# A change to a kernel

A Trainium2 kernel in raw Bass. Each change is traced through the code before it is run; then its result is given, and at the end why.

## The inputs

From the reference program:

~~~python
D_MODEL = 2048
BATCH = 1
SEQ = 256
DEPTH = 1
N_META = 16
D_ATTN = D_MODEL // 2
N_HEADS_SB = 16
HEAD_DIM_SB = D_ATTN // N_HEADS_SB
D_POOL = D_MODEL // 4
POOL_WINDOWS = (2, 4, 8, 16)
N_POOL_GROUPS = len(POOL_WINDOWS)
POOL_GROUP_DIM = D_POOL // N_POOL_GROUPS
D_CONV = D_MODEL // 4
CONV_WIDTH = 31
D_MIX = D_ATTN + D_POOL + D_CONV
D_IN_PROJ = 3 * D_ATTN + D_POOL + 2 * D_CONV
D_FF = ((8 * D_MODEL + 3 * 256 - 1) // (3 * 256)) * 256
BLOCK_Q = 128
EPS = 1e-6
kernel_name = "hybrid_stickbreak_pool_conformer_trunk"
_drawn_inputs = setup_inputs
def setup_inputs(seed: int = 0) -> dict:
    key = jax.random.key(seed)
    ks = jax.random.split(key, 20)
    f32 = jnp.float32
    def nrm(k, shape, scale):
        return jax.random.normal(k, shape, f32) * scale
    def gain(k, shape):
        return 1.0 + 0.05 * jax.random.normal(k, shape, f32)
    return {
        "x": nrm(ks[0], (BATCH, SEQ, D_MODEL), 1.0),
        "meta_tokens": nrm(ks[1], (N_META, D_MODEL), 1.0),
        "pre_mix_g": gain(ks[2], (DEPTH, D_MODEL)),
        "w_in": nrm(ks[3], (DEPTH, D_MODEL, D_IN_PROJ), D_MODEL ** -0.5),
        "w_pool": nrm(ks[4], (DEPTH, N_POOL_GROUPS, POOL_GROUP_DIM, POOL_GROUP_DIM), POOL_GROUP_DIM ** -0.5),
        "pool_scale": gain(ks[5], (DEPTH, D_POOL)),
        "w_dw": nrm(ks[6], (DEPTH, CONV_WIDTH, D_CONV), CONV_WIDTH ** -0.5),
        "b_dw": nrm(ks[7], (DEPTH, D_CONV), 0.02),
        "conv_ln_g": gain(ks[8], (DEPTH, D_CONV)),
        "conv_ln_b": nrm(ks[9], (DEPTH, D_CONV), 0.02),
        "w_pw": nrm(ks[10], (DEPTH, D_CONV, D_CONV), D_CONV ** -0.5),
        "mix_out_g": gain(ks[11], (DEPTH, D_MIX)),
        "w_out": nrm(ks[12], (DEPTH, D_MIX, D_MODEL), D_MIX ** -0.5),
        "post_mix_g": gain(ks[13], (DEPTH, D_MODEL)),
        "pre_ffn_g": gain(ks[14], (DEPTH, D_MODEL)),
        "w_gate": nrm(ks[15], (DEPTH, D_MODEL, D_FF), D_MODEL ** -0.5),
        "w_up": nrm(ks[16], (DEPTH, D_MODEL, D_FF), D_MODEL ** -0.5),
        "w_down": nrm(ks[17], (DEPTH, D_FF, D_MODEL), D_FF ** -0.5),
        "post_ffn_g": gain(ks[18], (DEPTH, D_MODEL)),
    }
def setup_inputs(seed=0):
    import zlib
    import numpy as np
    out = dict(_drawn_inputs(seed))
    spreads = {}
    factors = {'pool_scale': 2.684, 'b_dw': 3.513, 'conv_ln_b': 7.02}
    for name, (base, spread) in spreads.items():
        noise = np.random.default_rng([zlib.crc32(name.encode()), seed]).standard_normal(out[name].shape)
        drawn = base * np.exp(spread * noise) if base else spread * noise
        out[name] = __import__('jax').numpy.asarray(drawn.astype(out[name].dtype))
    for name, factor in factors.items():
        out[name] = (out[name] * factor).astype(out[name].dtype)
    return out
~~~

## The kernel

This version passes the check below. Parts that the changes do not touch are left out, as marked.

~~~python
from contextlib import ExitStack
import concourse.bass as bass
from concourse import mybir
F32 = mybir.dt.float32
F32R = mybir.dt.float32r
ALU = mybir.AluOpType
ACT = mybir.ActivationFunctionType
AX = mybir.AxisListType
P = 128
EPS = 1e-6
NEG = -1e30
WSLOTS = 4
CK = 4
BLK = 256
DCOLS = 512
LAG = 3
WARM_LOAD, WARM_SUM, WARM_ROWS, WARM_FFN = 5, 2, 10, 23
def build_trunk(nc, x, meta, pre_mix_g, w_in, w_pool, pool_scale, w_dw, b_dw, conv_ln_g, conv_ln_b, w_pw,
                mix_out_g, w_out, post_mix_g, pre_ffn_g, w_gate, w_up, w_down, post_ffn_g, out):
    _, SEQ, D = x.shape
    META = meta.shape[0]
    TOK = META + SEQ
    NQ = SEQ // P
    KT = D // P
    TAPS, DC = w_dw.shape[1], w_dw.shape[2]
    NPG, PG = w_pool.shape[1], w_pool.shape[2]
    DP = NPG * PG
    DA = D - DP - DC
    DH = 64
    FF = w_gate.shape[2]
    FT = FF // P
    CT = DC // P
    PT = DP // P
    KPAD = 3 * P
    GROUPS = DA // BLK
    HPG = BLK // DH
    assert NQ == 2 and P < TOK - P and TOK <= KPAD and PG == P
    Q_CONV = 0
    Q_POOL = Q_CONV + 4 * CK
    Q_ATT = Q_POOL + 2 * CK
    PER_G = 3 * CK
    Q_OUT = Q_ATT + GROUPS * PER_G
    FIRST = 5
    NOB = D // BLK
    Q_FFN = Q_OUT + NOB * CK
    NFB = FF // BLK
    Q_DOWN = Q_FFN + 2 * CK * NFB
    DN = D // DCOLS
    DCH = FT
    SC = (Q_ATT + PER_G)
    C_POOL, C_A, C_GATE = 3 * DA, 3 * DA + DP, 3 * DA + DP + DC
    def pair_at(n):
        g, h = n // HPG, n % HPG
        if g == GROUPS - 1:
            return Q_OUT + 1 + 4 * (h // 2)
        return SC + PER_G * g + 1 + 4 * (h // 2)
    NH = GROUPS * HPG
    PAIRS = NH // 2
    PAIR_AT = {pair_at(n): n // 2 for n in range(0, NH, 2)}
    SUMS, VALUES, NEAR = 3, 4, 2
    VT_AT = {SC + PER_G * g - 1: g for g in range(GROUPS)}
    Q_TAPS = Q_POOL + CK
    TAP_FROM = 3 * CK
    POOL_AT = Q_POOL + 2 * CK + LAG + 1
    TAP_ORDER = [(w, t) for pair in range(CT // 2) for w in range(TAPS) for t in (2 * pair, 2 * pair + 1)]
    TAPS_AT, n_taps = {}, 0
    for q in range(TAP_FROM, SC + PER_G + 4):
        many = 0 if q in (POOL_AT, POOL_AT + 1, pair_at(2) + SUMS + NEAR - 1) else 1 if q - NEAR in PAIR_AT else 2 if q + 1 - SUMS - NEAR in PAIR_AT else 4
        TAPS_AT[q] = range(n_taps, min(n_taps + many, len(TAP_ORDER)))
        n_taps = TAPS_AT[q].stop
    assert n_taps == len(TAP_ORDER)
    VEC_AT = CK
    HALF, QUART = D // 2, D // 4
    MSEG = P // META
    XBANKS = 6
    PE_MIX = Q_POOL + 12
    PE_SSP = Q_POOL + 16
    PE_LNM = Q_TAPS + TAPS - 1
    PE_LNV = PE_LNM + 4
    PE_PW = PE_LNV + 9
    PE_SSC = PE_PW + 6
    PE_SSA = Q_OUT + 13
    X_AGAIN = Q_OUT + 14
    OUT_K = KT // 2
    SIDE_G = DN_OUT = D // DCOLS
    OUT_G = 2 * DN_OUT
    OC = OUT_K // 2
    KT0 = {True: DA // P, False: 0}
    pool_bank = [0, 5]
    OUT_PIECES = [[slice(0, D // 2), slice(D // 2, D)],
                  [slice(0, D // 2), slice(D // 2, 3 * D // 4), slice(3 * D // 4, 7 * D // 8), slice(7 * D // 8, D)]]
    LAST = 4
    WIDE = 2 * DCOLS
    DW = D // WIDE
    NFG = FF // DCOLS
    NG = NFG + DW
    SEVEN_F, SEVEN_U = (0, 1, 2, 3), (11, 12, 13, 14, 15, 16, 17, 18, 19)
    SUM_AT = {4: 11, 10: 12, 12: 13, 18: 14, 22: 15, 24: 16, 28: 17, 32: 18, 36: 19}
    SUM_NO = {d: i for i, d in enumerate(SUM_AT.values())}
    F_SUM_AT = {10: 0, 12: 1, 13: 2, 14: 3}
    WITH_SPARE, WITH_SLOTS = range(1, 10), range(1, 9)
    ROUND = ["PPPPPPPP"] + ["PZPZPZZP" if g in WITH_SPARE else "PPZPZPZP" for g in range(1, NFG)] + ["PPPPZPPZPPZPPZPZPZPZPP", "PPPZPZPZPZPZPZPZPZPZPP"]
    BEGIN = [Q_FFN + KT * g for g in range(NFG)] + [Q_DOWN + FT * n for n in range(DW)]
    END = Q_DOWN + DW * FT
    def in_turn(g):
        sevens = list(SEVEN_F if g < NFG else SEVEN_U)[:ROUND[g].count("Z")]
        plain = sorted((d for d in range(len(ROUND[g])) if d not in sevens), key=lambda d: g < NFG or d not in SEVEN_U)
        return [(sevens if c == "Z" else plain).pop(0) for c in ROUND[g]]
    TURNS = [in_turn(g) for g in range(NG)]
    SEVENS = [(g, d) for g in range(NG) for d, c in zip(TURNS[g], ROUND[g]) if c == "Z"]
    SEVEN_NO = {gd: z for z, gd in enumerate(SEVENS)}
    SEVENS_TO = [sum(1 for k, _ in SEVENS if k <= g) for g in range(NG)]
    FOLD = [2 * ROUND[g].rindex("Z") + 1 if "Z" in ROUND[g] else -1 for g in range(NG)]
    QUARTERS = [(0, 0), (0, 1), (1, 0), (1, 1)]
    INNER_AT = 5
    FOLDS_F = len(QUARTERS) * (NFG - 1)
    assert DW == 2 and ROUND[NG - 1].endswith("P" * (LAST // 2)) and all(d in SUM_NO for d in SEVEN_U)
    def place_of(q):
        g = max(g for g in range(NG) if BEGIN[g] <= q)
        ch = q - BEGIN[g]
        return g, ch, TURNS[g][ch // 2]
    IN_PRODUCT = {BEGIN[g] + 3: g for g in WITH_SPARE}
    IN_FOLD = {BEGIN[g + 1] + 1: g for g in WITH_SPARE}
    BY_POOL = sorted([*IN_PRODUCT, *IN_FOLD])
    POOL_NO = {q: i for i, q in enumerate(BY_POOL)}
    def lo_by_dve(q):
        return q + 1 - sum(1 for a in BY_POOL if a <= q)
    def buffers_of(z):
        g, d = SEVENS[z]
        return (z - SEVENS_TO[g - 1] + 1) % 2 if g in WITH_SPARE else 0
    def before_in_buffers(z):
        return max((y for y in range(z) if buffers_of(y) == buffers_of(z)), default=None)
    RSLOTS = WSLOTS + 2
    RAW_AT, RAW_BEFORE, RAW_COUNT = {}, {}, {}
    last_in = {r: Q_FFN - WSLOTS + r for r in range(WSLOTS)}
    counts = {r: 16 * (Q_FFN // WSLOTS) if r < WSLOTS else 0 for r in range(RSLOTS)}
    for q in range(Q_FFN, END):
        if q % 2 == 0:
            last_in.update({r: last_in.get(r, -1) for r in range(WSLOTS, RSLOTS)})
            roomy = place_of(q)[0] in WITH_SLOTS
            at = min(range(0, RSLOTS if roomy else WSLOTS, 2), key=lambda r: last_in[r])
        r = at + q % 2
        counts[r] += 32 if place_of(q)[0] < NFG else 16
        RAW_AT[q], RAW_BEFORE[q], RAW_COUNT[q] = r, last_in[r], counts[r]
        last_in[r] = q
    assert Q_FFN % WSLOTS == 0
    def raw_at(q):
        return q % WSLOTS if q < Q_FFN else RAW_AT[q]
    def landed(q):
        return 16 * (q // WSLOTS + 1) if q < Q_FFN else RAW_COUNT[q]
    with ExitStack() as ctx:
        top = [(nc.sbuf_base + 63) // 64 * 64]
        def place(nbytes):
            at = top[0]
            top[0] += nbytes
            return at
        def sb_at(name, shape, dt, at):
            return nc.alloc_sbuf_tensor_at(name, shape, dt, offset=at)
        CE = CK * BLK
        CST = 640
        raw = sb_at("raw", [P, WSLOTS, CE], F32, place(4 * WSLOTS * CE))
        w_hi = sb_at("w_hi", [P, WSLOTS, CE], F32R, place(4 * WSLOTS * CE))
        w_lo = sb_at("w_lo", [P, WSLOTS, CE], F32R, place(4 * WSLOTS * CE))
        a_in = place(4 * KT * 2 * TOK)
        u = sb_at("u", [P, KT, 2, TOK], F32R, a_in)
        uf = sb_at("uf", [P, KT, 2, SEQ], F32R, a_in)
        gmix = sb_at("gmix", [P, D], F32, a_in + 4 * (KT * 2 * TOK - D))
        gbc = sb_at("gbc", [P, D], F32, a_in)
        a_acc, a_sums = a_in + 4 * D, a_in + 4 * D + 4 * NQ * WIDE
        f_acc = [sb_at("f_acc0", [P, NQ, WIDE], F32, a_acc), sb_at("f_acc1", [P, NQ, WIDE], F32, a_sums)]
        IN_U = (a_in + 8 * KT * TOK - a_sums) // (24 * P)
        sums_u = sb_at("sums_u", [P, IN_U, 3, 2, P], F32R, a_sums)
        rows_d = f_acc[0][:, 0, 0:2 * SEQ].rearrange("p (k t) -> p k t", k=2)
        sums_d = f_acc[0][:, 0, 2 * SEQ:2 * SEQ + 4 * P].rearrange("p (s t) -> p s t", s=4)
        a_xt = place(4 * KT * SEQ)
        ysb = sb_at("ysb", [P, NQ, D], F32, a_xt)
        tx = sb_at("tx", [P, 4, DCOLS], F32, a_xt)
        t_lo = sb_at("t_lo", [P, 4, DCOLS], F32R, a_xt)
        t_hi = sb_at("t_hi", [P, 4, DCOLS], F32R, a_xt + 16 * DCOLS)
        a_inner = top[0] + 4 * KT * SEQ + 4 * CST
        a_spare = a_inner + 4 * 4 * max(WITH_SPARE) * 2 * SEQ
        tx2 = sb_at("tx2", [P, 4, DCOLS], F32, a_spare)
        t_lo2 = sb_at("t_lo2", [P, 4, DCOLS], F32R, a_spare)
        t_hi2 = sb_at("t_hi2", [P, 4, DCOLS], F32R, a_spare + 16 * DCOLS)
        sums_of, hi_of, lo_of = (tx, tx2), (t_hi, t_hi2), (t_lo, t_lo2)
        raw_x = sb_at("raw_x", [P, 2, CE], F32, a_inner + 4 * 4 * max(WITH_SLOTS) * 2 * SEQ)
        def raw_of(q):
            r = raw_at(q)
            return raw[:, r, :] if r < WSLOTS else raw_x[:, r - WSLOTS, :]
        def raw_pair(q):
            r = raw_at(q)
            return raw[:, r:r + 2, :] if r < WSLOTS else raw_x[:, :, :]
        rows_u = tx[:, 0, :].rearrange("p (k t) -> p k t", k=2)
        sums_w = tx[:, 1, :].rearrange("p (s t) -> p s t", s=4)
        xs = sb_at("xs", [P, NQ, D], F32, a_xt)
        diag = xs[:, 0, 0:NQ * P].rearrange("p (m t) -> p m t", m=NQ)
        a_y = place(4 * KT * SEQ)
        h2rows = sb_at("h2rows", [P, NQ, D], F32, a_y)
        sums_f = sb_at("sums_f", [P, len(SEVEN_F), 4, 2, P], F32R, a_y)
        gated = [sb_at("gated0", [P, DCOLS], F32, a_in + 4 * KT * 2 * SEQ), sb_at("gated1", [P, DCOLS], F32, a_inner + 4 * FT * 2 * SEQ)]
        assert 4 * DCOLS <= 8 * KT * (TOK - SEQ)
        sums_y = sb_at("sums_y", [P, max(len(SEVEN_U) - IN_U, 1), 3, 2, P], F32R, a_y)
        assert 32 * P * len(SEVEN_F) <= 4 * KT * SEQ and 24 * P * (len(SEVEN_U) - IN_U) <= 4 * KT * SEQ
        side = sb_at("side", [P, KT * SEQ], F32, a_y)
        a_c = place(4 * CST)
        cst = sb_at("cst", [P, CST], F32, a_c)
        cst_r = sb_at("cst_r", [P, CST], F32R, a_c)
        a_ff = place(4 * FT * 2 * SEQ)
        place(4 * DCOLS)
        assert a_inner == a_ff and a_spare + 32 * DCOLS <= a_ff + 4 * FT * 2 * SEQ
        ffn = sb_at("ffn", [P, FT, 2, SEQ], F32R, a_ff)
        AR = (FT - KT) * 2 * SEQ
        arena = sb_at("arena", [P, AR], F32, a_ff + 4 * KT * 2 * SEQ)
        arena_r = sb_at("arena_r", [P, AR], F32R, a_ff + 4 * KT * 2 * SEQ)
        assert top[0] <= nc.sbuf_usable_end
        def carve(tensor, at, *dims):
            n = 1
            for d in dims:
                n *= d
            ap = tensor[:, at:at + n]
            if len(dims) == 2:
                ap = ap.rearrange("p (a b) -> p a b", a=dims[0])
            if len(dims) == 3:
                ap = ap.rearrange("p (a b c) -> p a b c", a=dims[0], b=dims[1])
            return ap, at + n
        ident, c = carve(cst, 0, P)
        ones, c = carve(cst, c, P)
        NV = 3 * KT + PT + 3 * CT
        NB = NV - KT
        vec, c = carve(cst, c, NV)
        dw, c = carve(cst, c, TAPS * CT)
        eps, c = carve(cst, c, 1)
        ss0, c = carve(cst, c, 3)
        ssx, c = carve(cst, c, NQ, 2)
        ident_r, _ = carve(cst_r, c, P)
        blk, c = carve(cst, c, P)
        r0, c = carve(cst, c, 3)
        ssd, c = carve(cst, c, NQ, DN)
        sst, c = carve(cst, c, NQ)
        rd, c = carve(cst, c, NQ)
        ra, c = carve(cst, c, NQ)
        ssy, c = carve(cst, c, NQ, DN)
        ssr, c = carve(cst, c, NQ)
        r1, c = carve(cst, c, NQ)
        ssh, c = carve(cst, c, NQ)
        r2c, c = carve(cst, c, NQ)
        assert c <= CST
        V_PRE, V_MIX, V_FFN = 0, KT, 2 * KT
        V_PS, V_BDW = 3 * KT, 3 * KT + PT
        V_LNG, V_LNB = V_BDW + CT, V_BDW + 2 * CT
        wpw, c = carve(side, 0, CT, DC)
        wpl, c = carve(side, c, NPG, PG)
        sq4, c = carve(side, c, CT, SEQ)
        xmt = sq4[:, 0, :].rearrange("p (k t) -> p k t", k=KT)
        xmg = sq4[:, 1, :].rearrange("p (k t) -> p k t", k=KT)
        acc_o, c = carve(side, c, SEQ)
        sq_o, c = carve(side, c, SEQ)
        assert c <= KT * SEQ
        GP = TAPS - 1
        SM = TOK - META + (TOK - P) + (TOK - 2 * P)
        S0, S1, S2 = 0, TOK - META, TOK - META + TOK - P
        glu, c = carve(arena, 0, CT, GP + TOK)
        xsm = arena[:, c:c + D // MSEG]
        cy, c = carve(arena, c, CT, SEQ)
        mf, c = carve(arena, c, CT, SEQ)
        mask, c = carve(arena, c, SM)
        negtri_r, _ = carve(arena_r, c, P)
        negtri, c = carve(arena, c, P)
        negones_r, _ = carve(arena_r, c, P)
# ... lines 270 to 305 left out
        ps = ctx.enter_context(nc.psum_tensor("ps", [P, 8, 512], F32))
        def sem(name):
            return ctx.enter_context(nc.semaphore(name))
# ... lines 309 to 347 left out
        t_made, t_hi_done, t_lo_done, t_used, s_step, s_hi, s_lo, x0_kept, x_step, fold_done, x_hi, x_lo, \
            ident_rounded, f_turned, h2_kept, h2_back0, h2_back1 = (sem(n) for n in ("t_made", "t_hi_done", "t_lo_done", "t_used", "s_step", "s_hi", "s_lo",
                                              "x0_kept", "x_step", "fold_done", "x_hi", "x_lo", "ident_rounded", "f_turned",
                                              "h2_kept", "h2_back0", "h2_back1"))
        h2_back = [h2_back0, h2_back1]
        def tiles(w):
            return w.rearrange("a (kt p) n -> p (a kt) n", p=P)
        win_v, wout_v, wg_v, wu_v, wd_v = tiles(w_in), tiles(w_out), tiles(w_gate), tiles(w_up), tiles(w_down)
        out_v = out.rearrange("a (m p) d -> p (a m) d", p=P)
        def acc_of(m, cols):
            n = cols.start // WIDE
            return f_acc[n][:, m, cols.start - n * WIDE:cols.stop - n * WIDE]
        def quarter(g, m, j):
            return ps[:, 4 * (g % 2) + 2 * j + m, :]
        def sevens_bank(g, k):
            return ps[:, 4 * ((g + 1) % 2) + k, :]
        def row_sum_of(g, d, s, h):
            if g < NFG:
                return sums_f[:, SEVEN_F.index(d), s, h, :]
            i = SUM_NO[d]
            return sums_u[:, i, s, h, :] if i < IN_U else sums_y[:, i - IN_U, s, h, :]
        def three_sums_of(d, h):
            i = SUM_NO[d]
            return sums_u[:, i, :, h, :] if i < IN_U else sums_y[:, i - IN_U, :, h, :]
        def turned_at(kt, m):
            if kt < CK:
                return ps[:, 4 + 2 * m + kt // 2, kt % 2 * P:(kt % 2 + 1) * P]
            return ps[:, 4 + kt % CK, m * P:(m + 1) * P]
        SCALED = ((1, 0, 12, 16), (2, 1, 6, 10), (3, 1, 10, 16))
# ... lines 377 to 500 left out
            def add_tiles(src, n):
                pool.tensor_tensor(sq4[:, 0:2, :], src[:, 0:2, :], src[:, 2:4, :], ALU.add).then_inc(tiles_added, 1)
                pool.wait_ge(tiles_added, 2 * n - 1)
                pool.tensor_tensor(sq4[:, 0, :], sq4[:, 0, :], sq4[:, 1, :], ALU.add).then_inc(tiles_added, 1)
# ... lines 505 to 522 left out
        def hi_view(ap):
            return ap.bitcast(F32)
        def x_turned(kt, lo=0, hi=SEQ):
            at = kt // XBANKS % 2 * SEQ
            return ps[:, 2 + kt % XBANKS, at + lo:at + hi]
        @block.scalar
        def _(act):
            def split_hi(q, slot, turn):
                act.wait_ge(raw_landed[raw_at(q)], landed(q))
                if not isinstance(q, int) or q >= WSLOTS:
                    act.wait_ge(chunks_used, q - WSLOTS + 1)
                act.activation(w_hi[:, slot, :], raw_of(q), ACT.Copy).then_inc(hi_done, 1)
            def split(q):
                split_hi(q, q % WSLOTS, q // WSLOTS)
            step = [0]
            def inv_rms(dst, src, n, done):
                act.activation(dst, src, ACT.Ln, bias=eps[0:dst.shape[0]], scale=1.0 / n).then_inc(log_step, 1)
                step[0] += 1
                act.wait_ge(log_step, step[0])
                act.activation(dst, dst, ACT.Exp, scale=-0.5).then_inc(done, 1)
# ... lines 543 to 561 left out
            def input_tiles(kts):
                for kt in kts:
                    act.wait_ge(u_made, kt + 1)
                    act.activation(u[:, kt, 0, META:TOK], x_turned(kt), ACT.Copy,
                                   scale=vec[:, V_PRE + kt:V_PRE + kt + 1]).then_inc(u_hi, 1)
# ... lines 567 to 589 left out
            def weights(pr):
                act.wait_ge(lw_done, pr + 1)
                act.activation(wt[:, pr % 2], wt[:, pr % 2], ACT.Exp).then_inc(wt_done, 1)
# ... lines 593 to 599 left out
            def y_squares(n, m):
                act.wait_ge(y_done, NQ * n + m + 1)
                if n or m:
                    act.wait_ge(y_sq, NQ * n + m)
                act.activation(h2rows[:, NQ - 1, D - DCOLS:D], ysb[:, m, n * DCOLS:(n + 1) * DCOLS], ACT.Square,
                               accum_out=ssy[:, m, n:n + 1]).then_inc(y_sq, 1)
# ... lines 606 to 713 left out
            def mixed_rms(m):
                act.wait_ge(ssr_done, m + 1)
                inv_rms(r1[:, m:m + 1], ssr[:, m:m + 1], D, r1_done)
            def first_input_hi(m, *kts):
                for kt in kts:
                    act.wait_ge(turned, CK * m + kt // 2 * 2 + 2)
                    act.activation(uf[:, kt, 0, m * P:(m + 1) * P], turned_at(kt, m), ACT.Copy,
                                   scale=vec[:, V_FFN + kt:V_FFN + kt + 1]).then_inc(h2_hi, 1)
            def input_hi(quad):
                for kt in range(quad * CK, (quad + 1) * CK):
                    act.wait_ge(turned, 2 * quad * CK + CK + kt % CK + 1)
                    act.activation(uf[:, kt, 0, :], ps[:, 4 + kt % CK, 0:SEQ], ACT.Copy,
                                   scale=vec[:, V_FFN + kt:V_FFN + kt + 1]).then_inc(h2_hi, 1)
            def row_squares(m):
                act.wait_ge(rows_done, 7 + m)
                act.activation(yg[:, m, :], h2rows[:, m, :], ACT.Square, accum_out=ssh[:, m:m + 1]).then_inc(h2_sq, 1)
# ... lines 730 to 753 left out
            def silu(b):
                for m in range(NQ):
                    if b:
                        act.wait_ge(fold_done, len(QUARTERS) * (b - 1) + m + 1)
                    else:
                        act.wait_ge(chunks_used, BEGIN[1])
                        act.wait_ge(r2c_done, 1)
                        act.wait_ge(h2_kept, 16 * NQ)
                    act.wait_ge(f_turned, b)
                    act.activation(gated[m][:, :], quarter(b, m, 0), ACT.Silu, scale=r2c[:, m:m + 1]).then_inc(silu_done, 1)
            def inner_hi(b):
                act.wait_ge(f_turned, b + 1)
                act.copy(ffn[:, 4 * b:4 * b + 4, 0, :],
                         ps[:, 4 * (b % 2) + 2:4 * (b % 2) + 4, :].rearrange("p b (c t) -> p (b c) t", c=2)).then_inc(f_hi, 1)
            def input_sums_hi(i):
                act.wait_ge(s_step, 5 * (i + 1))
                act.wait_ge(h2_kept, 16 * NQ)
                act.wait_ge(h2_sq, NQ)
                act.copy(sums_f[:, i, :, 0, :], sums_w).then_inc(s_hi, 2)
            def first_half_hi(q):
                slot = q % WSLOTS
                act.wait_ge(raw_landed[raw_at(q)], landed(q))
                act.wait_ge(chunks_used, q - WSLOTS + 1)
                act.copy(w_hi[:, slot, 0:DCOLS], raw_of(q)[:, 0:DCOLS]).then_inc(hi_done, 1)
            def weight_sums_hi(z):
                b = buffers_of(z)
                for h in range(2):
                    act.wait_ge(t_made, 3 * z + h + 2)
                    act.copy(hi_of[b][:, 2 * h:2 * h + 2, :], sums_of[b][:, 2 * h:2 * h + 2, :]).then_inc(t_hi_done, 1)
            def row_sums_hi(d):
                i = SUM_NO[d] + len(SEVEN_F)
                act.wait_ge(s_step, 5 * (i + 1))
                if (NFG, d) not in SEVEN_NO:
                    act.wait_ge(chunks_used, Q_DOWN + 2 * TURNS[NFG].index(d) + 1)
                act.copy(three_sums_of(d, 0), sums_d[:, 0:3, :]).then_inc(s_hi, 1)
                act.copy(ffn[:, 2 * d, 0, P:SEQ], sums_d[:, 3, :]).then_inc(s_hi, 1)
            def squares(g, m, j, k):
                if k:
                    act.wait_ge(dsq_done, k)
                c = 2 * (g - NFG) + j
                act.activation(tx[:, 0, :], quarter(g, m, j), ACT.Square,
                               accum_out=ssd[:, m, c:c + 1]).then_inc(dsq_done, 1)
            def first_block_kept(g):
                act.wait_ge(t_used, 4 * SEVENS_TO[g])
                x0 = tx[:, 0, :] if g < NFG else f_acc[g - NFG][:, 0, 0:DCOLS]
                act.copy(x0, sevens_bank(g, 0)).then_inc(x0_kept, 1)
            for q in range(Q_FFN + 10, END + 4):
                if q in IN_FOLD:
                    first_block_kept(IN_FOLD[q])
                if q < END:
                    g, ch, d = place_of(q)
                    z = SEVEN_NO.get((g, d))
                    if z is not None and ch % 2 == 0:
                        first_half_hi(q)
                    elif q in IN_PRODUCT:
                        if g > 1:
                            split(q)
                        silu(g - 1)
                        if g == 1:
                            split(q)
                        weight_sums_hi(z)
                    else:
                        split(q)
                        if z is not None:
                            weight_sums_hi(z)
                    if g == 0 and ch == 10:
                        row_squares(1)
                    if g == 0 and ch == 11:
                        act.wait_ge(h2_sq, NQ)
                        inv_rms(r2c, ssh, D, r2c_done)
                        act.preload_act_table_set("silu_and_others")
                    if 1 <= g <= NFG and ch == 3 and q not in IN_PRODUCT:
                        silu(g - 1)
                    if 1 <= g <= NFG and ch == INNER_AT:
                        inner_hi(g - 1)
                    if g == 0 and ch - 1 in F_SUM_AT:
                        input_sums_hi(F_SUM_AT[ch - 1])
                    if g == NFG and ch - 1 in SUM_AT:
                        row_sums_hi(SUM_AT[ch - 1])
                    if g == NFG and ch == 4:
                        act.preload_act_table_set("natural_log_exp_and_others")
                        act.wait_ge(chunks_used, Q_DOWN)
                        act.dma_start(gbc[:, :], post_ffn_g.to_broadcast([P, D])).then_inc(gbc_landed, 16)
                g, ch, d = place_of(q - 4)
                if ch == FOLD[g] and q not in IN_FOLD:
                    first_block_kept(g)
                if g == NFG and ch == FT - 1:
                    for k, (m, j) in enumerate(QUARTERS):
                        act.wait_ge(fold_done, FOLDS_F + k + 1)
                        squares(g, m, j, k)
            for k, (m, j) in enumerate(QUARTERS):
                if k < len(QUARTERS) - 1:
                    act.wait_ge(fold_done, FOLDS_F + len(QUARTERS) + k + 1)
                else:
                    act.wait_ge(half_made, len(QUARTERS))
                squares(NG - 1, m, j, len(QUARTERS) + k)
                if j == 1:
                    act.wait_ge(sst_done, m + 1)
                    inv_rms(rd[:, m:m + 1], sst[:, m:m + 1], D, rd_done)
        @block.vector
        def _(dve):
            def split_lo(q, slot):
                dve.wait_ge(hi_done, q + 1)
                dve.tensor_tensor(w_lo[:, slot, :], raw_of(q), hi_view(w_hi[:, slot, :]),
                                  ALU.subtract).then_inc(lo_done, 1)
            def split(q):
                split_lo(q, q % WSLOTS)
            for m in range(NQ):
                dve.wait_ge(x_landed[m], 16)
                dve.scalar_tensor_tensor(xs[:, m, 0:HALF], xr[:, m, 0:HALF], 1.0, xr[:, m, 0:HALF], ALU.mult, ALU.mult,
                                         accum_out=ssx[:, m, 0:1]).then_inc(ss_dve, 1)
                dve.wait_ge(ss_dve, 2 * m + 1)
                dve.wait_ge(ss_act, m + 2)
                dve.tensor_tensor(ss0[:, m:m + 1], ssx[:, m, 0:1], ssx[:, m, 1:2], ALU.add).then_inc(ss_dve, 1)
                dve.wait_ge(r0_done, m + 2)
                dve.wait_ge(const_ready, 1)
                dve.tensor_scalar(diag[:, m, :], ident, r0[:, m:m + 1], None, ALU.mult).then_inc(diag_made, 1)
            def input_tiles(kts):
                for kt in kts:
                    dve.wait_ge(u_hi, kt + 1)
                    dve.scalar_tensor_tensor(u[:, kt, 1, META:TOK], x_turned(kt), vec[:, V_PRE + kt:V_PRE + kt + 1],
                                             hi_view(u[:, kt, 0, META:TOK]), ALU.mult, ALU.subtract).then_inc(u_lo, 1)
            dve.wait_ge(half_hi, 1)
            dve.tensor_tensor(w_lo[:, 0, 0:DCOLS], raw[:, 0, 0:DCOLS], hi_view(w_hi[:, 0, 0:DCOLS]),
                              ALU.subtract).then_inc(half_lo, 1)
            input_tiles(range(0, 2))
            dve.wait_ge(hi_done, 1)
            dve.tensor_tensor(w_lo[:, 0, DCOLS:CE], raw[:, 0, DCOLS:CE], hi_view(w_hi[:, 0, DCOLS:CE]),
                              ALU.subtract).then_inc(lo_done, 1)
            input_tiles(range(2, 6))
            split(1)
            input_tiles(range(6, 10))
            split(2)
            input_tiles(range(10, 14))
            split(3)
            input_tiles(range(14, 16))
            mask2 = mask.rearrange("p (a t) -> p a t", a=1).to_broadcast([P, 2, SM])
            def masked(pr):
                dve.wait_ge(z_made, pr + 1)
                dve.tensor_tensor(zm, ps[:, 5:7, 0:SM], mask2, ALU.add).then_inc(zm_done, 1)
            def softplus(pr):
                dve.wait_ge(lg_done, pr + 1)
                dve.scalar_tensor_tensor(sp, zm, 0.0, lg, ALU.max, ALU.add).then_inc(sp_done, 1)
            def softplus_split(pr):
                dve.wait_ge(sp_done, pr + 1)
                dve.tensor_copy(sp_hi, sp).then_inc(sp_hi_done, 1)
                dve.wait_ge(sp_hi_done, pr + 1)
                dve.tensor_tensor(sp_lo, sp, hi_view(sp_hi), ALU.subtract).then_inc(sp_lo_done, 1)
            def log_weights(pr):
                dve.wait_ge(sum_made, pr + 1)
                if pr >= 2:
                    dve.wait_ge(o_made, pr - 1)
                dve.scalar_tensor_tensor(wt[:, pr % 2], ps[:, 5:7, 0:SM], 0.0, mask2,
                                         ALU.min, ALU.add).then_inc(lw_done, 1)
# ... lines 908 to 918 left out
            def both(r):
                return r.rearrange("p (a t) -> p a t", a=1).to_broadcast([P, 2, SEQ])
            def attn_part(n, m):
                cols = slice(n * DCOLS, (n + 1) * DCOLS)
                dve.wait_ge(part_kept, n + 1)
                dve.wait_ge(ra_done, 1)
                dve.scalar_tensor_tensor(ysb[:, m, cols], ps[:, 2 * ((n + 1) % 2) + m, :], ra[:, m:m + 1], ysb[:, m, cols],
                                         ALU.mult, ALU.add).then_inc(y_done, 1)
            def gained(n, m):
                cols = slice(n * DCOLS, (n + 1) * DCOLS)
                dve.wait_ge(y_done, NQ * n + m + 1)
                dve.tensor_tensor(yg[:, m, cols], ysb[:, m, cols], gmix[:, cols], ALU.mult).then_inc(yg_done, 1)
            def row_sum(m):
                dve.wait_ge(y_sq, NQ * (DN_OUT - 1) + m + 1)
                dve.tensor_reduce(ssr[:, m:m + 1], ssy[:, m, :], AX.X, ALU.add).then_inc(ssr_done, 1)
            def rows(m, n):
                cols = slice(n * DCOLS, (n + 1) * DCOLS)
                dve.wait_ge(r1_done, m + 1)
                dve.wait_ge(yg_done, NQ * n + m + 1)
                dve.scalar_tensor_tensor(h2rows[:, m, cols], yg[:, m, cols], r1[:, m:m + 1], xrow[:, m, cols],
                                         ALU.mult, ALU.add).then_inc(rows_done, 1)
            def first_input_lo(m, *kts):
                for kt in kts:
                    dve.wait_ge(h2_hi, CK * m + kt // 2 * 2 + 2)
                    cols = slice(m * P, (m + 1) * P)
                    dve.scalar_tensor_tensor(uf[:, kt, 1, cols], turned_at(kt, m), vec[:, V_FFN + kt:V_FFN + kt + 1],
                                             hi_view(uf[:, kt, 0, cols]), ALU.mult, ALU.subtract).then_inc(h2_lo, 1)
            def input_lo(*kts):
                for kt in kts:
                    dve.wait_ge(h2_hi, CK + kt + 1)
                    dve.scalar_tensor_tensor(uf[:, kt, 1, :], ps[:, 4 + kt % CK, 0:SEQ],
                                             vec[:, V_FFN + kt:V_FFN + kt + 1], hi_view(uf[:, kt, 0, :]),
                                             ALU.mult, ALU.subtract).then_inc(h2_lo, 1)
# ... lines 952 to 1075 left out
            def inner_product(b):
# ... lines 1077 to 1080 left out
                for m in range(NQ):
                    dve.wait_ge(silu_done, NQ * b + m + 1)
                    dve.wait_ge(r2c_done, 1)
                    if b:
                        dve.wait_ge(fold_done, len(QUARTERS) * (b - 1) + NQ + m + 1)
                        dve.wait_ge(f_turned, b)
                    dve.scalar_tensor_tensor(gated[m][:, :], quarter(b, m, 1), r2c[:, m:m + 1], gated[m][:, :],
                                             ALU.mult, ALU.mult).then_inc(p_done, 1)
            def inner_lo(b):
                dve.wait_ge(f_hi, b + 1)
                dve.tensor_tensor(ffn[:, 4 * b:4 * b + 4, 1, :],
                                  ps[:, 4 * (b % 2) + 2:4 * (b % 2) + 4, :].rearrange("p b (c t) -> p (b c) t", c=2),
                                  hi_view(ffn[:, 4 * b:4 * b + 4, 0, :]), ALU.subtract).then_inc(f_lo, 1)
            def first_half_lo(q):
                slot = q % WSLOTS
                dve.wait_ge(hi_done, q + 1)
                dve.tensor_tensor(w_lo[:, slot, 0:DCOLS], raw_of(q)[:, 0:DCOLS], hi_view(w_hi[:, slot, 0:DCOLS]),
                                  ALU.subtract).then_inc(lo_done, 1)
            def weight_sums(q, z):
                two_chunks = raw_pair(q - 1)
                b11, b12, b22 = (two_chunks[:, k, j * DCOLS:(j + 1) * DCOLS] for k, j in ((0, 0), (0, 1), (1, 1)))
                for k in range(2):
                    dve.wait_ge(raw_landed[raw_at(q - 1 + k)], landed(q - 1 + k))
                sums, y = sums_of[buffers_of(z)], before_in_buffers(z)
                if z <= 1:
                    dve.wait_ge(s_lo, 2 * len(SEVEN_F))
                if y is not None:
                    dve.wait_ge(t_used, 4 * y + 1)
                if y is not None and buffers_of(z) == 0:
                    dve.wait_ge(fold_done, len(QUARTERS) * max(min(SEVENS[z][0], NFG) - 1, 0))
                dve.tensor_tensor(sums[:, 0, :], b12, b11, ALU.add).then_inc(t_made, 1)
                first_half_lo(q - 1)
                if y is not None:
                    dve.wait_ge(t_used, 4 * y + (4 if buffers_of(y) else 2))
                dve.wait_ge(t_made, 3 * z + 1)
                dve.tensor_tensor(sums[:, 1, :], b22, sums[:, 0, :], ALU.subtract).then_inc(t_made, 1)
                if y is not None:
                    dve.wait_ge(t_used, 4 * y + 4)
                dve.wait_ge(t_made, 3 * z + 2)
                dve.tensor_tensor(sums[:, 2:4, :], two_chunks[:, :, 0:DCOLS],
                                  sums[:, 1:2, :].to_broadcast([P, 2, DCOLS]), ALU.add).then_inc(t_made, 1)
            def weight_sums_lo(z):
                b = buffers_of(z)
                dve.wait_ge(t_made, 3 * z + 3)
                for h in range(2):
                    dve.wait_ge(t_hi_done, 2 * z + h + 1)
                    dve.tensor_tensor(lo_of[b][:, 2 * h:2 * h + 2, :], sums_of[b][:, 2 * h:2 * h + 2, :],
                                      hi_view(hi_of[b][:, 2 * h:2 * h + 2, :]), ALU.subtract).then_inc(t_lo_done, 1)
            def four_sums(i, hi, lo, r, s):
                a11, a12, a21, a22 = (r[:, k, m * P:(m + 1) * P] for m in range(2) for k in range(2))
                dve.tensor_tensor(r, hi_view(hi), hi_view(lo), ALU.add).then_inc(s_step, 1)
                dve.wait_ge(s_step, 5 * i + 1)
                dve.tensor_tensor(s[:, 0, :], a21, a22, ALU.add).then_inc(s_step, 1)
                dve.tensor_tensor(s[:, 3, :], a11, a21, ALU.subtract).then_inc(s_step, 1)
                dve.wait_ge(s_step, 5 * i + 2)
                dve.tensor_tensor(s[:, 1, :], s[:, 0, :], a11, ALU.subtract).then_inc(s_step, 1)
                dve.wait_ge(s_step, 5 * i + 4)
                dve.tensor_tensor(s[:, 2, :], a12, s[:, 1, :], ALU.subtract).then_inc(s_step, 1)
            def input_sums(i):
                d = SEVEN_F[i]
                dve.wait_ge(h2_lo, KT + CK)
                dve.wait_ge(y_sq, NQ * DN)
                dve.wait_ge(yg_done, NQ * DN)
                four_sums(i, uf[:, 2 * d:2 * d + 2, 0, :], uf[:, 2 * d:2 * d + 2, 1, :], rows_u, sums_w)
            def input_sums_lo(i):
                dve.wait_ge(s_step, 5 * (i + 1))
                dve.wait_ge(s_hi, 2 * (i + 1))
                dve.tensor_tensor(sums_f[:, i, :, 1, :], sums_w, hi_view(sums_f[:, i, :, 0, :]),
                                  ALU.subtract).then_inc(s_lo, 2)
            def row_sums(d):
                dve.wait_ge(chunks_used, Q_DOWN)
                dve.wait_ge(f_lo, d // 2 + 1)
                four_sums(SUM_NO[d] + len(SEVEN_F), ffn[:, 2 * d:2 * d + 2, 0, :], ffn[:, 2 * d:2 * d + 2, 1, :], rows_d, sums_d)
            def row_sums_lo(d):
                i = SUM_NO[d] + len(SEVEN_F)
                dve.wait_ge(s_step, 5 * (i + 1))
                dve.wait_ge(s_hi, 2 * (i + 1))
                dve.tensor_tensor(three_sums_of(d, 1), sums_d[:, 0:3, :], hi_view(three_sums_of(d, 0)),
                                  ALU.subtract).then_inc(s_lo, 1)
                dve.tensor_tensor(ffn[:, 2 * d, 1, P:SEQ], sums_d[:, 3, :], hi_view(ffn[:, 2 * d, 0, P:SEQ]),
                                  ALU.subtract).then_inc(s_lo, 1)
            def folded(g, m, j):
                if g < NFG:
                    return tx[:, 2 * m + j, :]
                return f_acc[g - NFG][:, m, j * DCOLS:(j + 1) * DCOLS]
            def fold_sums(g):
                m1, m5, m7, m6 = (sevens_bank(g, k) for k in range(4))
                x0, x1, x2, x3 = (folded(g, m, j) for m, j in QUARTERS)
                dve.wait_ge(t_used, 4 * SEVENS_TO[g])
                dve.wait_ge(x0_kept, g)
                dve.tensor_tensor(x3, m6, x0, ALU.subtract).then_inc(x_step, 1)
                dve.wait_ge(x_step, 4 * g - 3)
                x12 = tx[:, 1:3, :] if g < NFG else f_acc[g - NFG].rearrange("p m (j w) -> p (m j) w", j=2)[:, 1:3, :]
                m57 = ps[:, 4 * ((g + 1) % 2) + 1:4 * ((g + 1) % 2) + 3, :]
                dve.tensor_tensor(x12, m57, x3.rearrange("p (a w) -> p a w", a=1).to_broadcast([P, 2, DCOLS]),
                                  ALU.add).then_inc(x_step, 2)
                dve.wait_ge(x_step, 4 * g - 1)
                dve.tensor_tensor(x3, m5, x2, ALU.add).then_inc(x_step, 1)
            def fold(g, m, j):
                dve.wait_ge(x_step, 4 * g)
                if g < NFG:
                    dve.wait_ge(chunks_used, BEGIN[g + 1])
                dve.tensor_tensor(quarter(g, m, j), quarter(g, m, j), folded(g, m, j),
                                  ALU.subtract if (m, j) == (1, 0) else ALU.add).then_inc(fold_done, 1)
            def fold_up(g):
                dve.tensor_tensor(ps[:, 4 * (g % 2) + 2:4 * (g % 2) + 4, :], ps[:, 4 * (g % 2) + 2:4 * (g % 2) + 4, :],
                                  tx.rearrange("p (m j) w -> p j m w", j=2)[:, 1], ALU.add).then_inc(fold_done, 2)
            def scaled_quarter(g, m, j, k):
                n = g - NFG
                dve.wait_ge(dsq_done, k + 1)
                if n < DW - 1 or (m, j) != QUARTERS[-1]:
                    dve.wait_ge(fold_done, FOLDS_F + k + 1)
                cols = slice(j * DCOLS, (j + 1) * DCOLS)
                dve.tensor_tensor(f_acc[n][:, m, cols], quarter(g, m, j),
                                  gbc[:, n * WIDE + j * DCOLS:n * WIDE + (j + 1) * DCOLS], ALU.mult).then_inc(f_done, 1)
            for q in range(Q_FFN + 10, END + 4):
                if q < END:
                    g, ch, d = place_of(q)
                    z = SEVEN_NO.get((g, d))
                    if q in IN_PRODUCT:
                        weight_sums(q, z)
                    if 1 <= g <= NFG and ch == 3:
                        dve.wait_ge(chunks_used, BEGIN[g])
                        inner_product(g - 1)
                    if z is None and q not in POOL_NO:
                        split(q)
                    elif q in IN_PRODUCT:
                        weight_sums_lo(z)
                    elif z is not None and ch % 2:
                        weight_sums(q, z)
                        split(q)
                        weight_sums_lo(z)
                    if 1 <= g <= NFG and ch == INNER_AT:
                        inner_lo(g - 1)
                    if g == 0 and ch - 1 in F_SUM_AT:
                        input_sums_lo(F_SUM_AT[ch - 1])
                    if g == 0 and ch in F_SUM_AT:
                        input_sums(F_SUM_AT[ch])
                    if g == NFG and ch - 1 in SUM_AT:
                        row_sums_lo(SUM_AT[ch - 1])
                    if g == NFG and ch in SUM_AT:
                        row_sums(SUM_AT[ch])
                g, ch, d = place_of(q - 4)
                if ch == FOLD[g]:
                    fold_sums(g)
                if g == NFG and ch == FT - 1:
                    dve.wait_ge(chunks_used, q - 3)
                    dve.wait_ge(gbc_landed, 16)
                    for m, j in QUARTERS:
                        fold(g, m, j)
                    for k, (m, j) in enumerate(QUARTERS):
                        scaled_quarter(g, m, j, k)
            last_x = f_acc[DW - 1][:, NQ - 1, DCOLS:WIDE]
            dve.wait_ge(x_step, 4 * (NG - 1))
            dve.tensor_copy(t_hi[:, 0, :], last_x).then_inc(x_hi, 1)
            dve.wait_ge(x_hi, 1)
            dve.tensor_tensor(t_lo[:, 3, :], last_x, hi_view(t_hi[:, 0, :]), ALU.subtract).then_inc(x_lo, 1)
            def last_fold(k):
                dve.wait_ge(half_made, k + 1)
                fold(NG - 1, *QUARTERS[k])
            def last_scaled(k):
                scaled_quarter(NG - 1, *QUARTERS[k], len(QUARTERS) + k)
            def token_sum(m):
                dve.wait_ge(dsq_done, len(QUARTERS) + 2 * m + 2)
                dve.tensor_reduce(sst[:, m:m + 1], ssd[:, m, :], AX.X, ALU.add).then_inc(sst_done, 1)
            def residual(m):
                dve.wait_ge(rd_done, m + 1)
                dve.wait_ge(f_done, len(QUARTERS) + 2 * m + 2)
                dve.wait_ge(h2_back[m], 16)
                for piece in OUT_PIECES[m]:
                    dve.scalar_tensor_tensor(acc_of(m, piece), acc_of(m, piece), rd[:, m:m + 1],
                                             h2rows[:, m, piece], ALU.mult, ALU.add).then_inc(res_done, 1)
            last_fold(0)
            last_fold(1)
            last_scaled(0)
            token_sum(0)
            last_scaled(1)
            last_fold(2)
            residual(0)
            last_scaled(2)
            token_sum(1)
            last_scaled(3)
            residual(1)
        @block.tensor
        def _(pe):
            def products(q, slot, kts, rhs, outs, first, last, one_bank):
                pe.wait_ge(lo_done, q + 1)
                for k, kt in enumerate(kts):
                    x_hi, x_lo = rhs(kt)
                    for m in range(2):
                        at = slice(k * BLK + m * P, k * BLK + (m + 1) * P)
                        start = first and k == 0
                        pe.matmul(outs[m], w_hi[:, slot, at], x_hi, start=start and not (one_bank and m), stop=False,
                                  skip_group_check=True)
                        pe.matmul(outs[m], w_hi[:, slot, at], x_lo, start=False, stop=False, skip_group_check=True)
                        mm = pe.matmul(outs[m], w_lo[:, slot, at], x_hi, start=False,
                                       stop=last and k == len(kts) - 1, skip_group_check=True)
                mm.then_inc(chunks_used, 1)
            def pairs(q, slot, kts, fresh, bank, first, last):
                pe.wait_ge(lo_done, q + 1)
                for k, kt in enumerate(kts):
# ... lines 1282 to 1290 left out
            def normed(kt, lo=0):
                return u[:, kt, 0, lo:TOK], u[:, kt, 1, lo:TOK]
            def merged(kt):
                return ffn[:, kt, 0, :], ffn[:, kt, 1, :]
            def two(bank):
                return [ps[:, bank, 0:SEQ], ps[:, bank, SEQ:2 * SEQ]]
            def wide(bank):
                return [ps[:, bank, 0:TOK], ps[:, bank + 1, 0:TOK]]
            def column_sums(dst, srcs, made):
                for n, s in enumerate(srcs):
                    mm = pe.matmul(dst, ones, s, start=n == 0, stop=n == len(srcs) - 1)
                mm.then_inc(made, 1)
            def keep_warm(n):
                for _ in range(n):
                    pe.matmul(ps[:, 1, 0:P], ones, ones, start=True, stop=True)
# ... lines 1306 to 1338 left out
            LATER = {0: [(1, range(6, 10))], 1: [(1, range(10, 12)), (0, range(12, 14)), (1, range(12, 14))],
# ... lines 1340 to 1366 left out
            def proj(q0, outs, one_bank=False, lo=0):
                for s in range(CK):
                    early_work(q0 + s)
                    pe.wait_ge(u_lo, (s + 1) * CK)
                    products(q0 + s, s, range(s * CK, (s + 1) * CK), lambda kt: normed(kt, lo), outs,
                             s == 0, s == CK - 1, one_bank)
# ... lines 1373 to 1420 left out
            def values(kt):
                g, t = 2 * kt // HPG, 2 * kt % HPG // 2
                pe.wait_ge(wt_done, kt + 1)
                if kt:
                    pe.wait_ge(o_lo, kt)
                for k, (at, t0) in enumerate(tiles_of):
                    for e in range(2):
                        mm = pe.matmul(ps[e * DH:(e + 1) * DH, 7, t * SEQ + t0 - META:(t + 1) * SEQ],
                                       vT[g % 2][:, k, t * P + e * DH:t * P + (e + 1) * DH],
                                       wt[:, kt % 2, e, at:at + TOK - t0], start=k == 0, stop=k == 2,
                                       skip_group_check=True)
                mm.then_inc(o_made, 1)
# ... lines 1433 to 1549 left out
            def turn(quad, halves):
                if quad:
                    pe.wait_ge(h2_lo, CK + quad * CK)
                for m in halves:
                    for kt in range(quad * CK, (quad + 1) * CK):
                        pe.transpose(turned_at(kt, m), h2rows[:, m, kt * P:(kt + 1) * P], ident).then_inc(turned, 1)
# ... lines 1556 to 1566 left out
            def three(o, a, b, start=False, stop=False):
                pe.matmul(o, a[0], b[0], start=start, stop=False)
                pe.matmul(o, a[0], b[1], start=False, stop=False)
                return pe.matmul(o, a[1], b[0], start=False, stop=stop)
            def left(g, kt, m):
                src = uf if g < NFG else ffn
                return [src[:, kt, h, m * P:(m + 1) * P] for h in range(2)]
            def right(q, j):
                at = slice(j * DCOLS, (j + 1) * DCOLS)
                return [w_hi[:, q % WSLOTS, at], w_lo[:, q % WSLOTS, at]]
            def weights_split(q):
                if q in POOL_NO:
                    pe.wait_ge(lo_pool, POOL_NO[q] + 1)
                else:
                    pe.wait_ge(lo_done, lo_by_dve(q))
            def plain_products(q, quarters):
                g, ch, d = place_of(q)
                kt, chs = 2 * d + ch % 2, 2 * len(ROUND[g])
                weights_split(q)
                if g >= NFG:
# ... lines 1587 to 1597 left out
                def row_sum(s):
                    return [row_sum_of(g, d, s, h) for h in range(2)]
                def weight_sum(t):
                    return [hi_of[buffers_of(z)][:, t, :], lo_of[buffers_of(z)][:, t, :]]
# ... lines 1602 to 1633 left out
            def turn_inner(b):
                pe.wait_ge(p_done, NQ * (b + 1))
                for m in range(NQ):
                    for t in range(4):
                        at = t % 2 * SEQ + m * P
                        mm = pe.transpose(ps[:, 4 * (b % 2) + 2 + t // 2, at:at + P], gated[m][:, t * P:(t + 1) * P], ident)
                mm.then_inc(f_turned, 1)
            def idle(n):
                for _ in range(n):
                    pe.matmul(ps[:, 3, 0:SEQ], ffn[:, 0, 0, 0:P], ffn[:, 0, 0, :], start=True, stop=True)
# ... lines 1644 to 1659 left out
            for g in range(1, NG):
                if g == 1:
                    pe.wait_ge(h2_lo, CK + KT)
                else:
                    pe.wait_ge(x_step, 4 * (g - 1))
                chs = 2 * len(ROUND[g])
                for ch in range(chs if g < NG - 1 else chs - LAST):
                    q = BEGIN[g] + ch
                    if g <= NFG and ch == 2 and g not in WITH_SPARE:
                        turn_inner(g - 1)
                    if (g, TURNS[g][ch // 2]) not in SEVEN_NO:
                        plain_products(q, QUARTERS).then_inc(chunks_used, 1)
                        if g in WITH_SPARE and ch == 4:
                            seven_products(q - 2, 1)
                    elif ch % 2 == 0:
                        seven_products(q, 0 if g in WITH_SPARE and ch == 2 else None)
            late = [(0, 0, FT - LAST, FT - 1), (0, 1, FT - LAST, FT - 1), (0, 0, FT - 1, FT), (0, 1, FT - 1, FT),
                    (1, 0, FT - LAST, FT), (1, 1, FT - LAST, FT)]
# ... lines 1678 to 1687 left out
_INS = ['x', 'meta_tokens', 'pre_mix_g', 'w_in', 'w_pool', 'pool_scale', 'w_dw', 'b_dw', 'conv_ln_g', 'conv_ln_b',
        'w_pw', 'mix_out_g', 'w_out', 'post_mix_g', 'pre_ffn_g', 'w_gate', 'w_up', 'w_down', 'post_ffn_g']
def kernel(**inputs):
# ... lines 1691 to 1695 left out
    for name in _INS:
        a = np.ascontiguousarray(inputs[name])
        arrays[f"in_{name}"] = a
        args.append(nc.dram_tensor(f"in_{name}", a.shape, mybir.dt.from_np(a.dtype), kind="ExternalInput").ap())
    out = nc.dram_tensor("out", inputs["x"].shape, F32, kind="ExternalOutput").ap()
# ... lines 1701 to 1704 left out
~~~

## The check

Each version is built for the chip and then run in the instruction-level simulator with its race detector on. The run must end, and the outputs must be finite and agree with the reference within bounds. A version can fail by a data race, a semaphore race, a deadlock, NaN or inf, wrong values, a read of memory that it has not written, or a refusal by the build. The simulator fills memory that was never written with NaN and refuses most reads of bytes that still belong to an earlier tile.

## Change 1, to the kernel above

~~~diff
--- before.py
+++ after.py
@@ -95,11 +95,12 @@
     NFG = FF // DCOLS
     NG = NFG + DW
     SEVEN_F, SEVEN_U = (0, 1, 2, 3), (11, 12, 13, 14, 15, 16, 17, 18, 19)
-    SUM_AT = {4: 11, 10: 12, 12: 13, 18: 14, 22: 15, 24: 16, 28: 17, 32: 18, 36: 19}
+    SUM_AT = {(NFG, 6): 11, (NFG, 10): 12, (NFG, 14): 13, (NFG, 16): 14, (NFG, 20): 15, (NFG, 24): 16, (NFG, 28): 17,
+              (NFG, 32): 18, (NFG + 1, 8): 19}
     SUM_NO = {d: i for i, d in enumerate(SUM_AT.values())}
     F_SUM_AT = {10: 0, 12: 1, 13: 2, 14: 3}
     WITH_SPARE, WITH_SLOTS = range(1, 10), range(1, 9)
-    ROUND = ["PPPPPPPP"] + ["PZPZPZZP" if g in WITH_SPARE else "PPZPZPZP" for g in range(1, NFG)] + ["PPPPZPPZPPZPPZPZPZPZPP", "PPPZPZPZPZPZPZPZPZPZPP"]
+    ROUND = ["PPPPPPPP"] + ["PZPZPZZP" if g in WITH_SPARE else "PPZPZPZP" for g in range(1, NFG)] + ["PPPPZPZPPZPZPZPZPZPZPP", "PPPZPZPZPZPZPZPZPZPZPP"]
     BEGIN = [Q_FFN + KT * g for g in range(NFG)] + [Q_DOWN + FT * n for n in range(DW)]
     END = Q_DOWN + DW * FT
     def in_turn(g):
@@ -168,10 +169,8 @@
         gbc = sb_at("gbc", [P, D], F32, a_in)
         a_acc, a_sums = a_in + 4 * D, a_in + 4 * D + 4 * NQ * WIDE
         f_acc = [sb_at("f_acc0", [P, NQ, WIDE], F32, a_acc), sb_at("f_acc1", [P, NQ, WIDE], F32, a_sums)]
-        IN_U = (a_in + 8 * KT * TOK - a_sums) // (24 * P)
+        IN_U = (a_in + 8 * KT * SEQ - a_sums) // (24 * P)
         sums_u = sb_at("sums_u", [P, IN_U, 3, 2, P], F32R, a_sums)
-        rows_d = f_acc[0][:, 0, 0:2 * SEQ].rearrange("p (k t) -> p k t", k=2)
-        sums_d = f_acc[0][:, 0, 2 * SEQ:2 * SEQ + 4 * P].rearrange("p (s t) -> p s t", s=4)
         a_xt = place(4 * KT * SEQ)
         ysb = sb_at("ysb", [P, NQ, D], F32, a_xt)
         tx = sb_at("tx", [P, 4, DCOLS], F32, a_xt)
@@ -207,6 +206,8 @@
         cst_r = sb_at("cst_r", [P, CST], F32R, a_c)
         a_ff = place(4 * FT * 2 * SEQ)
         place(4 * DCOLS)
+        rows_d = gated[0][:, :].rearrange("p (k t) -> p k t", k=2)
+        sums_d = gated[1][:, :].rearrange("p (s t) -> p s t", s=4)
         assert a_inner == a_ff and a_spare + 32 * DCOLS <= a_ff + 4 * FT * 2 * SEQ
         ffn = sb_at("ffn", [P, FT, 2, SEQ], F32R, a_ff)
         AR = (FT - KT) * 2 * SEQ
@@ -828,8 +829,8 @@
                         inner_hi(g - 1)
                     if g == 0 and ch - 1 in F_SUM_AT:
                         input_sums_hi(F_SUM_AT[ch - 1])
-                    if g == NFG and ch - 1 in SUM_AT:
-                        row_sums_hi(SUM_AT[ch - 1])
+                    if (g, ch - 1) in SUM_AT:
+                        row_sums_hi(SUM_AT[g, ch - 1])
                     if g == NFG and ch == 4:
                         act.preload_act_table_set("natural_log_exp_and_others")
                         act.wait_ge(chunks_used, Q_DOWN)
@@ -1150,6 +1151,7 @@
             def row_sums(d):
                 dve.wait_ge(chunks_used, Q_DOWN)
                 dve.wait_ge(f_lo, d // 2 + 1)
+                dve.wait_ge(f_turned, NFG)
                 four_sums(SUM_NO[d] + len(SEVEN_F), ffn[:, 2 * d:2 * d + 2, 0, :], ffn[:, 2 * d:2 * d + 2, 1, :], rows_d, sums_d)
             def row_sums_lo(d):
                 i = SUM_NO[d] + len(SEVEN_F)
@@ -1216,10 +1218,10 @@
                         input_sums_lo(F_SUM_AT[ch - 1])
                     if g == 0 and ch in F_SUM_AT:
                         input_sums(F_SUM_AT[ch])
-                    if g == NFG and ch - 1 in SUM_AT:
-                        row_sums_lo(SUM_AT[ch - 1])
-                    if g == NFG and ch in SUM_AT:
-                        row_sums(SUM_AT[ch])
+                    if (g, ch - 1) in SUM_AT:
+                        row_sums_lo(SUM_AT[g, ch - 1])
+                    if (g, ch) in SUM_AT:
+                        row_sums(SUM_AT[g, ch])
                 g, ch, d = place_of(q - 4)
                 if ch == FOLD[g]:
                     fold_sums(g)
~~~

### Trace

1. Hunks in order.
   - `SUM_AT` keys become `(g, ch)` pairs, and the row sums of `d=19` move to round `NFG + 1`.
   - `ROUND[NFG]` gets a new pattern of Z and P.
   - `IN_U` is computed from `SEQ` instead of `TOK`, which changes the split between `sums_u` and `sums_y`. The old `rows_d` and `sums_d` views on `f_acc[0]` go.
   - `rows_d` and `sums_d` become views of `gated[0]` and `gated[1]`.
   - The ACT test for `row_sums_hi` uses the pair key.
   - `row_sums` gains `dve.wait_ge(f_turned, NFG)`.
   - The DVE tests for `row_sums` and `row_sums_lo` use the pair key.

2. Constants. `D=2048`, `KT=16`, `TOK=272`, `SEQ=256`, `FF=5632`, `FT=44`, `NFG=11`, `DW=2`, `NG=13`. The new round 11 string `PPPPZPZPPZPZPZPZPZPZPP` has 22 letters, with Z at 4, 6, 9, 11, 13, 15, 17, 19: eight sevens against seven before. It ends in PP; the assert on the suffix concerns round 12, which is unchanged. `SUM_NO` still maps 11..19 to 0..8, so the assert on `SEVEN_U` holds. No `KeyError` arises in the printed users, since all three tests and lookups use pairs.

3. Turns. In round 11, `sevens` is 11..18. The plain list has 14 entries, sorted with members of `SEVEN_U` first: 19, 0..10, 20, 21, and the string has 14 P. Sevens sit at ch 8 (11), 12 (12), 18 (13), 22 (14), 26 (15), 30 (16), 34 (17), 38 (18). In round 12 the nine sevens start at positions 3, 5, ..., 19, so `d=19` is at ch 38.

4. Are the row sums made before their product? `row_sums` runs at ch 6, 10, 14, 16, 20, 24, 28, 32 for 11..18, with `row_sums_lo` one chunk later: 7, 11, 15, 17, 21, 25, 29, 33. First case: 7 before 8. Tightest second case: 11 before 12. Middle: 21 before 26. Last of the round: 33 before 38. For `d=19`: (12,8) and (12,9) before (12,38). DVE and ACT therefore never need a PE step that itself needs those sums. The wait of `seven_products` on `s_lo` is in a left-out part.

5. Semaphore counts. `four_sums` gives five `s_step` increments per `i`, with `i = SUM_NO[d] + 4`. The execution order is 11, 12, ..., 19, so waits for `5*(i+1)` match (for `d=19`, i=12, 65). `s_hi` gets 2 per sum: 26 at the end, matching `2 * (i + 1)`. No count is skipped.

6. Memory of `sums_u`. `a_sums` is `a_in + 16384`. Old `IN_U` was (34816-16384)//3072 = 6, ending exactly at `a_in + 34816`. `gated[0]` lies at `a_in + 32768`, 2048 bytes, so the old entry 5 would overlap the new `rows_d`. New `IN_U` is 16384//3072 = 5, ending at `a_in + 31744`. The collision is removed by the hunk itself.

7. Memory of `sums_y`. It now has 9-5 = 4 entries, 12288 bytes, within 16384 of `a_y`. `d=16` moves to entry 0. Does it overwrite a live `sums_f`? Its last readers are products of rounds below 11; `dve.wait_ge(chunks_used, Q_DOWN)` precedes `s_step`, which ACT waits for before copying. The same chain covers `uf` under `sums_u`.

8. The returning `h2rows` rows also live in `a_y`. Row 0 is bytes 0..8191, row 1 is 8192..16383. Before, `d=19` occupied entry 2, bytes 6144..9215, touching both rows, so both return loads had to come after its round 12 product. Now `d=19` is entry 3, bytes 9216..12287, and `d=18` is entry 2. Products run in order with 19 last, so a load placed after 19 is still after all of them. The issuing lines of these loads are left out.

9. `rows_d`: `gated[0]` is [128, 512] F32, viewed as 2x256. `sums_d`: `gated[1]` viewed as 4x128. `gated` is defined above the new lines, so the names exist. `gated[1]` starts at `a_inner + 90112`. `t_hi2` ends at `a_spare + 16384` = `a_inner + 73728 + 16384` = `a_inner + 90112`, so they touch without overlap, and `place(4 * DCOLS)` reserves the bytes. Both views are SBUF F32, legal for DVE and ACT.

10. Are `gated` readers finished? Block 10 is turned by `turn_inner(g - 1)` at round 11, ch 2. `f_turned` is incremented by the last transpose, reaching 11 = `NFG`. The Trainium skill, TensorE page, says matmuls start and complete in program order, so value 11 covers both `gated` tiles. The new wait in `row_sums` therefore closes the write after read. The silu write is ordered by `silu_done` before the product, and the product by `p_done` before the turn. No later `silu` exists: its bound is `1 <= g <= NFG`.

11. Can the new wait deadlock? The first `row_sums` is at ch 6. DVE has already issued `inner_product(10)` at ch 3 and `inner_lo(10)` at ch 5, the latter needing `f_hi`, which itself needs `f_turned` 11. So the value is already implied there, and the wait holds nothing back.

12. Reuse between sums. The closest pair is `row_sums_lo(13)` at ch 15 and `row_sums(14)` at ch 16. ACT's reads of `sums_d` end before `s_hi` reaches `2*(i+1)`, awaited by `row_sums_lo`. DVE's own reads are covered by `s_step` waits before the next writes: those of `rows_d` by the wait in `row_sums_lo`, those of `sums_d` by the first wait in `four_sums`. Within `four_sums`, each dependent read has its `s_step` wait.

13. Overwrite of `ffn[:, 2 * d, ...]`. For 11..18 there is no plain product in round 11. For 19, `TURNS[NFG].index(19)` is 0, and the wait is for `Q_DOWN + 1`. Chunk 0 reads kt 38 = `2*d`, which is the tile overwritten; chunk 1 reads kt 39, untouched. In round 12, 19 is a seven and its sums are read at (12,8) from still unchanged data.

14. `f_acc[0]` conflict. Round 11 folds write it from `q-4` = ch 39, that is ch 43, and the scaled quarters run at round 12, ch 3. With the old views, sums at (12,8) would have destroyed it; the new views sit in `gated`. `f_acc[1]` covers 8192 bytes, entries 0..2 of `sums_u` (11, 12, 13), consumed well before its first write at the end of round 12.

15. Weight sums. The new ZPZ spacing in round 11 already exists in round 12. `before_in_buffers` and `SEVENS_TO` follow the string. `weight_sums` waits for `t_used` of the previous seven, two chunk pairs back, whose chunks are already split. `FOLD[11]` stays 39. Slots in `RAW_AT` do not depend on the letters. No cycle appears.

16. Availability of plain `d`: 19 at ch 0 needs block 9, made in round 10 at ch 5; 20 and 21 need block 10 and come last. The wait in `plain_products` is left out. One more seven-product pair changes rounding only slightly.

17. Forecast. No fault was found in printed lines. The riskiest new access is `four_sums` writing into `gated`, closed by `dve.wait_ge(f_turned, NFG)` together with the smaller `IN_U`. Remaining doubt lies in the unseen return loads and the unseen waits of `seven_products`. A pass is expected.

Verdict before the run: it passes the check (chance of passing: 85 in 100).

### Result

The version passed the check. It also gave the right result on a Trainium2 chip.

## Why change 1 passed

A near version read memory that it had not written, or went out of bounds:

~~~text
RuntimeError: Attempt to read data for sbuf tensor sums_u_58 (id: 15) accessed memory that's potentially conflicting with
  - gated0_70 (line 159, 
~~~

From that version to this one:

~~~diff
--- before.py
+++ after.py
@@ -170,5 +170,5 @@
         a_acc, a_sums = a_in + 4 * D, a_in + 4 * D + 4 * NQ * WIDE
         f_acc = [sb_at("f_acc0", [P, NQ, WIDE], F32, a_acc), sb_at("f_acc1", [P, NQ, WIDE], F32, a_sums)]
-        IN_U = (a_in + 8 * KT * TOK - a_sums) // (24 * P)
+        IN_U = (a_in + 8 * KT * SEQ - a_sums) // (24 * P)
         sums_u = sb_at("sums_u", [P, IN_U, 3, 2, P], F32R, a_sums)
         a_xt = place(4 * KT * SEQ)
~~~

The riskiest place is the new home of `rows_d`, a view of `gated[0]` at `a_in + 32768`, 2048 bytes long. `a_sums` is `a_in + 16384` and one entry of `sums_u` takes 3072 bytes. The old bound with `TOK` gives (34816 - 16384) // 3072 = 6 entries, so entry 5 spans `a_in + 31744` to `a_in + 34816` and contains all of `gated[0]`. The bound with `SEQ` gives 5 entries, ending at `a_in + 31744`, and entry 5 moves to `sums_y`.

The near version kept `TOK`. Its message names a read of `sums_u` that conflicts with `gated0`. The reader and the step are not named. Entry 5 belongs to `d=16`, made at ch 24 and 25 and used by the seven at ch 30. The likely overwrite is `row_sums(17)` at ch 28, whose `four_sums` writes `rows_d` before that use.

The kernel before the change kept `rows_d` in `f_acc[0]`, and PE's turn of block 10, the last reader of `gated[0]`, had finished before those sums, so six entries were safe there. The other side, `gated` still being read by PE, is closed by `dve.wait_ge(f_turned, NFG)`. The deciding rule is the code's own byte layout, confirmed by the message: bytes holding live sums may not be scratch.

The trace in hindsight. The forecast was right. Step 6 decided it: the byte sums for `IN_U` give 6 and 5 entries and name the clash with `gated[0]`, which is what the near version met. Step 10 closes the other side with `f_turned`.

Step 15 has one false phrase: "two chunk pairs back". In round 11 the sevens at positions 6 and 9 are three pairs apart, and the first one, at position 4, is six pairs after the last of round 10, at position 6 of 8. The `t_used` waits do not depend on that distance. The other counts hold on recount.

Steps 4, 8 and 16 leaned on left-out waits and loads. The pass settles those doubts for this version.

To carry over. When scratch views move onto a buffer that shares addresses with an array of saved entries, recompute in bytes where the last entry ends, and check that the old owner's final reader is awaited before the first scratch write.
